# A change to a kernel

A Trainium2 kernel in Tile. Each change is traced through the code before it is run; then its result is given, and at the end why.

## The inputs

From the reference program:

~~~python
D_MODEL = 1024
BATCH = 1
SEQ = 1024
DEPTH = 1
HEAD_DIM = 64
N_HEADS = 4
BRANCH_W = N_HEADS * HEAD_DIM
N_BRANCH = 4
Q_BLOCK = 128
CMP_BLOCK = 32
SEL_BLOCK = 64
SEL_TOPK = 16
NSA_WINDOW = 512
SWA_WINDOW = 128
SWA_KV_HEADS = 2
RET_CHUNK = 128
RMS_EPS = 1e-6
LN_EPS = 1e-5
NEG_INF = -1e30
TINY = 1e-30
FORCED_SCORE = 1e4
IN_WIDTHS = (
    BRANCH_W, 6 * HEAD_DIM, 3 * N_HEADS, BRANCH_W,
    BRANCH_W, SWA_KV_HEADS * HEAD_DIM, SWA_KV_HEADS * HEAD_DIM, BRANCH_W,
    BRANCH_W, BRANCH_W, BRANCH_W, BRANCH_W,
    BRANCH_W, BRANCH_W, BRANCH_W, BRANCH_W,
)
IN_W = sum(IN_WIDTHS)
IN_OFFSETS = tuple(int(v) for v in np.cumsum(IN_WIDTHS)[:-1])
D_MIX = D_MODEL
D_CONF = D_MIX // 4
D_ATT = D_MIX // 4
D_SC = D_MIX // 4
D_POOL = D_MIX - D_CONF - D_ATT - D_SC
N_ATT_HEADS = D_ATT // HEAD_DIM
CONF_KERNEL = 31
SC_KERNEL = 3
POOL_WINDOWS = (2, 4, 8, 16)
N_POOL_GROUPS = len(POOL_WINDOWS)
POOL_GROUP_DIM = D_POOL // N_POOL_GROUPS
D_FF = 4 * D_MODEL
def setup_inputs(seed=0):
    out = dict(first_inputs(seed))
    for name, value in second_inputs(seed + 1).items():
        if name != "x":
            out[name + "_2"] = value
    return out
def setup_inputs(seed=0):
    import zlib
    import numpy as np
    out = dict(_drawn_inputs(seed))
    spreads = {}
    factors = {'b_ada': 3.53,
     'norm_g': 3.641,
     'cmp_pos': 8.0,
     'sink': 200.0,
     'b_forget_2': 8.0,
     'conf_ln_g_2': 3.643,
     'conf_ln_b_2': 21.35,
     'pool_scale_2': 2.775,
     'g_ple_pre_2': 5.764}
    for name, (base, spread) in spreads.items():
        noise = np.random.default_rng([zlib.crc32(name.encode()), seed]).standard_normal(out[name].shape)
        drawn = base * np.exp(spread * noise) if base else spread * noise
        out[name] = jnp.asarray(drawn.astype(out[name].dtype))
    for name, factor in factors.items():
        out[name] = (out[name] * factor).astype(out[name].dtype)
    return out
~~~

## The kernel

This version passes the check below. Parts that the changes do not touch are left out, as marked.

~~~python
from contextlib import ExitStack
import numpy as np
import concourse.bass as bass
import concourse.tile as tile
from concourse import mybir
from concourse._compat import with_exitstack
F32 = mybir.dt.float32
F32R = mybir.dt.float32r
AF = mybir.ActivationFunctionType
ALU = mybir.AluOpType
AX = mybir.AxisListType
PSUM = bass.MemoryType.PSUM
DRAM = bass.MemoryType.DRAM
P = 128
S = 1024
D = 1024
NT = S // P
KC = D // P
NEG = -1e30
# ... lines 20 to 26 stand in the diff
    f = np.float32
    p = np.arange(P)[:, None]
    c = {}
    rel = p + 896 - np.arange(1024)[None, :]
    c["trel"] = np.where(rel >= 0, -rel, NEG)
    rel = p + 512 - np.arange(640)[None, :]
    c["wrel"] = np.where((rel >= 0) & (rel < 512), -rel, NEG)
    rel = p + 128 - np.arange(256)[None, :]
    b = np.where((rel >= 0) & (rel < 128), -rel, NEG)
    c["brel"], c["brel2"] = b[:, :128], b[:, 128:]
    t = (np.arange(NT)[None, :, None] * P + p[:, :, None])
    dist = t - (np.arange(32)[None, None, :] * 32 + 31)
    c["crel"] = np.where(dist >= 0, -dist, NEG).reshape(P, 256)
    lg = np.log(f(1.0) - np.asarray(2.0 ** (-5.0 - np.arange(4)), f)).astype(f)
    i = np.arange(P)
    diff = (i[None, :] - i[:, None]).astype(f)
    c["dm"] = np.concatenate([np.where(diff >= 0, np.exp(lg[h] * np.maximum(diff, 0)), 0) for h in range(4)], 1)
# ... lines 44 to 47 left out
    c["ident"] = np.eye(P)
# ... lines 49 to 59 left out
    for names in (_C1, _C2):
        a = np.concatenate([np.asarray(c[n], f) for n, _ in names], axis=1)
        assert a.shape == (P, sum(k for _, k in names))
        out.append(np.ascontiguousarray(a, f))
    return out
@with_exitstack
def hybrid_then_mix_kernel(ctx: ExitStack, tc, I, c1, c2, out, dbg=None, upto=99):
    nc = tc.nc
    ve, ac, po, pe, sy = nc.vector, nc.scalar, nc.gpsimd, nc.tensor, nc.sync
    dbg = dbg or {}
    main = ctx.enter_context(tc.tile_pool(name="main", bufs=1))
    ps = ctx.enter_context(tc.tile_pool(name="ps", bufs=1, space=PSUM))
    dram = ctx.enter_context(tc.tile_pool(name="dram", bufs=1, space=DRAM))
    NBLK, NW = _T["NBLK"], _T["NW"]
    uid = [0]
    cur = [main]
    def nm(s):
        uid[0] += 1
        return f"{s}_{uid[0]}"
    def blk(dt=F32, shape=(P, 1024)):
        return main.tile(list(shape), dt, name=nm("blk"), tag="blk", bufs=NBLK)
    def tmp(tag, n, bufs=2, dt=F32):
        return cur[0].tile([P, n], dt, name=nm(tag), tag=tag, bufs=bufs)
    def small(n, tag="sm", bufs=12):
        return main.tile([P, n], F32, name=nm(tag), tag=f"{tag}{n}", bufs=bufs)
    def bank(tag, bufs):
        return ps.tile([P, 512], F32, name=nm(tag), tag=tag, bufs=bufs)
    def mmb():
        return bank("mm", _T["MM"])
    def stb():
        return bank("s", _T["SB"])
    def trb():
        return bank("t", _T["TB"])
# ... lines 93 to 99 left out
    def copy(dst, src, eng, scale=None):
        if eng == "a":
            return ac.activation(dst, src, AF.Copy, scale=1.0 if scale is None else scale)
        if scale is None:
            return ve.tensor_copy(dst, src)
        return ve.tensor_scalar_mul(dst, src, scale)
    def sub_lo(lo, x, hi, eng="v", scale=1.0):
        if eng == "p":
            po.tensor_tensor(lo, x, hi.bitcast(F32), op=ALU.subtract)
        else:
            ve.scalar_tensor_tensor(out=lo, in0=x, scalar=scale, in1=hi.bitcast(F32), op0=ALU.mult, op1=ALU.subtract)
# ... lines 111 to 121 left out
    def split_w(w, raws, per, n, tag, bufs, hieng, loeng):
        for raw in raws:
            hi = main.tile([P, per, n], F32R, name=nm("wh"), tag=tag, bufs=bufs or NW)
            lo = main.tile([P, per, n], F32R, name=nm("wl"), tag=tag, bufs=bufs or NW)
# ... lines 126 to 129 left out
    def load_w(srcs, n, kc=KC, per=None, tag="w", bufs=None, hieng=None, loeng=None, dma=None):
        per = per or min(kc, 1024 // n)
        w = W()
        w.h, w.l, w.per = [], [], per
        raws = []
        for b in range(kc // per):
            raw = main.tile([P, per, n], F32, name=nm("wr"), tag=tag, bufs=bufs or NW)
            for src, c0 in srcs:
                (dma or sy).dma_start(raw[:, :, c0:c0 + src.shape[2]], src[:, b * per:(b + 1) * per, :])
            raws.append(raw)
            if len(raws) == _T["SG"] or b == kc // per - 1:
                split_w(w, raws, per, n, tag, bufs, hieng, loeng)
                raws = []
        w.hi = lambda k, c0, c1: w.h[k // per][:, k % per, c0:c1]
        w.lo = lambda k, c0, c1: w.l[k // per][:, k % per, c0:c1]
        return w
    def kview(ap):
        return ap.rearrange("(k p) n -> p k n", p=P)
    class A:
        def __init__(self, nk=KC):
            self.nk = nk
            self.h = [[None] * ((nk + 1) // 2) for _ in range(2)]
            self.l = [[None] * ((nk + 1) // 2) for _ in range(2)]
        def alloc(self, half, kp):
            self.h[half][kp] = blk(F32R, (P, 2, 512))
            self.l[half][kp] = blk(F32R, (P, 2, 512))
        def hi(self, k, half, c0=0, c1=512):
            return self.h[half][k // 2][:, k % 2, c0:c1]
        def lo(self, k, half, c0=0, c1=512):
            return self.l[half][k // 2][:, k % 2, c0:c1]
    def mm3(dst, items):
        n = len(items)
        for i, (sh, sl, mh, ml) in enumerate(items):
            pe.matmul(dst, sh, mh, start=(i == 0), stop=False)
            pe.matmul(dst, sh, ml, start=False, stop=False)
            last = pe.matmul(dst, sl, mh, start=False, stop=(i == n - 1))
        return last
    pend = []
    def later(n, fn):
        pend.append([n, fn])
    convs = []
    def conv_steps(n):
        for _ in range(n):
# ... lines 173 to 177 left out
    def product_done(last):
        conv_steps(_T["CPP"])
        due = []
        for e in pend:
            e[0] -= 1
            if e[0] <= 0:
                due.append(e)
        for e in due:
            pend.remove(e)
            with tc.issue_after(last.ins):
                e[1]()
    def gemm_T(dst, w, c0, a, half, ks=None):
        return mm3(dst, [(w.hi(k, c0, c0 + P), w.lo(k, c0, c0 + P), a.hi(k, half), a.lo(k, half))
                         for k in (ks or range(a.nk))])
    def gemm_N(dst, a, t, w, c0, c1, ks=None):
        half, o = t // 4, (t % 4) * P
        return mm3(dst, [(a.hi(k, half, o, o + P), a.lo(k, half, o, o + P), w.hi(k, c0, c1), w.lo(k, c0, c1))
                  for k in (ks or range(a.nk))])
    def transpose(dst, src, ident):
        pe.transpose(dst, src, ident)
    def dump(name, ap):
        if name in dbg:
            sy.dma_start(dbg[name], ap)
    C2 = const_tile(c2, _C2, "c2")
    ident = C2["ident"]
    mhalf = main.tile([P, 8], F32, name="mhalf", tag="mhalf", bufs=1)
    ve.memset(mhalf[:], -0.5)
    vecs = [("c", I["c"], 0, 8), ("b_ada", I["b_ada"], 0, 16), ("norm_g", I["norm_g"], 0, 8),
            ("ln_g", I["conf_ln_g_2"], 0, 2), ("ln_b", I["conf_ln_b_2"], 0, 2), ("pool_scale", I["pool_scale_2"], 0, 2)]
    vrow = blk(F32, (P, P))
    ncol = 0
    for _, ap, o, n in vecs:
        ac.dma_start(vrow[ncol:ncol + n, :], ap[0:1, o * P:(o + n) * P].rearrange("o (k p) -> (o k) p", p=P))
        ncol += n
    vps = trb()
    transpose(vps[:, :ncol], vrow[:ncol, :], ident[:ncol, :ncol])
    cols = main.tile([P, ncol], F32, name="cols", tag="cols", bufs=1)
    ve.tensor_copy(cols[:], vps[:, :ncol])
    V = {}
    o = 0
    for name, _, _, n in vecs:
        V[name] = cols[:, o:o + n]
        o += n
    def rstd_of(dst, ss, n, eps, m=1):
        ve.tensor_scalar(dst, ss, 1.0 / n, eps, op0=ALU.mult, op1=ALU.add)
        po.tensor_tensor(dst, dst, mhalf[:, :m], op=ALU.pow)
    def sumsq(dst, src, scr):
        ac.activation(scr, src, AF.Square, accum_out=dst)
    def row_bcast(ap, n, tag=None):
# ... lines 227 to 234 stand in the diff
        if prev[0] is None:
            d = sy.dma_start(dst, src)
        else:
            with tc.issue_after(prev[0].ins):
                d = sy.dma_start(dst, src)
        prev[0] = d
        return d
    w_ada = kview(I["w_ada"][0])
    w_in = kview(I["w_in"][0])
    hT = A()
    xin, xT = [None] * NT, {}
    def x_load(half):
        for t in range(4 * half, 4 * half + 4):
            xin[t] = blk()
            load(xin[t][:], x[t * P:(t + 1) * P, :])
    def x_norm(half):
        for t in range(4 * half, 4 * half + 4):
            xt = xin[t]
            ss = small(1)
            scr = cur[0].tile([P, 1024], F32, name=nm("scr"), tag="scr", bufs=1)
            sumsq(ss[:], xt[:], scr[:])
            r = small(1)
            rstd_of(r[:], ss[:], D, 1e-6)
# ... lines 258 to 279 stand in the diff
        dma_start = staticmethod(load)
    sc = main.tile([P, 8], F32, name="sc", tag="sc", bufs=1)
# ... lines 282 to 319 stand in the diff
                ve.scalar_tensor_tensor(out=uk, in0=wk, scalar=sc[:, k:k + 1], in1=uk, op0=ALU.mult, op1=ALU.add)
        return u
# ... lines 322 to 370 stand in the diff
    def const_group(c0, names):
        t = cur[0].tile([P, 1024], F32, name=nm("cst"), tag="cst", bufs=2)
        n = sum(k for _, k in _C1 if _ in names)
        ac.dma_start(t[:, :n], c1[:, c0:c0 + n])
        o = 0
        for nme, k in _C1:
            if nme in names:
                C1[nme] = t[:, o:o + k]
                o += k
        return t
    def z_group(a, w, evac, ms=(0, 1)):
        for half in range(2):
            z_half(a, w, half, evac, ms)
    def z_half(a, w, half, evac, ms=(0, 1)):
        for m in ms:
            b = mmb()
            last = gemm_T(b[:], w, m * P, a, half)
            evac(b, m, half)
            product_done(last)
    def tok_group(a, w, n, extra, put, ex=None):
        for t in range(NT):
            b = mmb()
            gemm_N(b[:, :n + extra], a, t, w, 0, n + extra)
            put(t, b[:, :n])
            if extra:
                copy(ex[:, t, :], b[:, n:n + extra], "v")
    class Y:
# ... lines 398 to 400 left out
        def pair(self):
            self.y.append(blk())
        def hi(self, k, half, c0=0, c1=512):
            return self.h[k][:, half * 512 + c0:half * 512 + c1]
        def lo(self, k, half, c0=0, c1=512):
            return self.l[k][:, half * 512 + c0:half * 512 + c1]
        def put(self, p, i, o_):
            join(self.y[p][:, i * P:(i + 1) * P], o_)
        def gate(self, p):
            c0 = self.cz + p * P
            w = load_w([(w_in[:, :, c0:c0 + P], 0)], P)
            self.h.append(blk(F32R))
            self.l.append(blk(F32R))
            def evac(b, m, half):
                y = self.y[p][:, half * 512:(half + 1) * 512]
                t = tmp("tz", 512)
                ac.activation(t[:], b[:], AF.Tanh, scale=0.5)
                ve.scalar_tensor_tensor(out=t[:], in0=t[:], scalar=1.0, in1=b[:], op0=ALU.add, op1=ALU.mult)
                po.tensor_tensor(y, y, t[:], op=ALU.mult)
                copy(self.hi(p, half), y, "a")
                sub_lo(self.lo(p, half), y, self.hi(p, half), "v")
            for half in range(2):
                z_half(hT, w, half, evac, (0,))
    fillers = []
    def fill(n=1):
        for _ in range(n):
            if fillers:
                fillers.pop(0)()
    pre_d, pre_todo = {}, [(b, g) for b in _T["PREO"] for g in range(4)]
    def pre(n=1):
        for b_, g in pre_todo[:n]:
            wm = kview(I["w_merge"][0, b_])
            w = load_w([(wm[:, :, g * 256:(g + 1) * 256], 0)], 256)
            for half in range(2):
                for m in range(2):
                    b = mmb()
                    last = gemm_T(b[:], w, m * P, hT, half)
                    t = tmp("tz", 512)
                    ac.activation(t[:], b[:], AF.Tanh, scale=0.5)
                    d = dram.tile([P, 512], F32, name=nm("pre"), tag=nm("pre"), bufs=1)
                    sy.dma_start(d[:], t[:])
                    pre_d[b_, 2 * g + m, half] = d
                    product_done(last)
        del pre_todo[:n]
# ... lines 445 to 450 stand in the diff
        v = [blk(F32, (P, 4, 256)), blk(F32, (P, 4, 256))]
        tok_group(hT, w, 256, 12, lambda t, b: copy(v[t // 4][:, t % 4, :], b, pick("vev", "av")), gate[:])
        g2 = gate[:].rearrange("p a b -> p (a b)")
# ... lines 454 to 459 stand in the diff
                             C1["xi"][:, p * P:(p + 1) * P].unsqueeze(1).to_broadcast([P, NT, P]), op=ALU.mult)
        R = [None, None]
        y = Y(3468)
        for p in range(2):
            y.pair()
        yT = y.y
        Rt = blk(F32, (P, 4, P))
        po.memset(Rt[:], 0.0)
        Rb = [[Rt[:, 2 * p + q, :] for q in range(2)] for p in range(2)]
        for n in range(NT):
            cs = slice(n * P, (n + 1) * P)
            vn = v[n // 4][:, n % 4, :]
            ops = obk()
            sTs = []
            for hh in range(2):
                sps = stb()
                r = slice(hh * 64, hh * 64 + 64)
                for p in range(2):
                    pe.matmul(sps[:, p * P:(p + 1) * P], kT[p][r, cs], qT[p][r, cs], start=True, stop=True)
                sT = cur[0].tile([P, 256], F32, name=nm("Pm"), tag="Pm", bufs=_T["PM"])
                ve.tensor_tensor(sT[:].rearrange("a (p i) -> a p i", p=2), sps[:, :256].rearrange("a (p i) -> a p i", p=2),
                                 C1["dm"].rearrange("a (p h i) -> a h p i", p=2, h=2)[:, hh], op=ALU.mult)
                sTs.append(sT)
# ... lines 483 to 489 left out
            if n < NT - 1:
                tp = trb()
                for p in range(2):
                    transpose(tp[:, p * P:(p + 1) * P], kT[p][:, cs], ident)
                kz = cur[0].tile([P, 256], F32, name=nm("kz"), tag="ty256", bufs=2)
                ve.tensor_mul(kz[:], tp[:, :256], C1["zeta"])
                for p in range(2):
# ... lines 497 to 499 left out
                    for hh in range(2):
                        r = slice(hh * 64, hh * 64 + 64)
                        if n == 0:
                            copy(Rn[r, r], u[r, r], "a")
                        else:
                            ve.scalar_tensor_tensor(out=Rn[r, r], in0=R[p][r, r], scalar=C2["gch"][r, p:p + 1],
                                                    in1=u[r, r], op0=ALU.mult, op1=ALU.add)
                    R[p] = Rn
            st = cur[0].tile([P, 4, 6], F32, name=nm("dst6"), tag="dst6", bufs=2)
            mv = cur[0].tile([P, 4, 2], F32, name=nm("dmv"), tag="dmv", bufs=2)
            for h in range(4):
                ve.bn_stats(st[:, h, :], ops[:, h * 64:(h + 1) * 64])
                ve.bn_aggr(mv[:, h, :], st[:, h, :])
            rs = small(4)
            ve.tensor_scalar(rs[:], mv[:, :, 1], 1e-5, None, op0=ALU.add)
            po.tensor_tensor(rs[:], rs[:], mhalf[:, :4], op=ALU.pow)
            yt = cur[0].tile([P, 256], F32, name=nm("Pm"), tag="Pm", bufs=_T["PM"])
            for h in range(4):
                ve.tensor_scalar(yt[:, h * 64:(h + 1) * 64], ops[:, h * 64:(h + 1) * 64], mv[:, h, 0:1], rs[:, h:h + 1],
                                 op0=ALU.subtract, op1=ALU.mult)
            tp = trb()
            for p in range(2):
                transpose(tp[:, p * P:(p + 1) * P], yt[:, p * P:(p + 1) * P], ident)
            for p in range(2):
                copy(yT[p][:, cs], tp[:, p * P:(p + 1) * P], "a", 0.5)
            if n in _T["PRE"]:
                pre()
        for p in range(2):
            y.gate(p)
        return y
    def q_stack(tiles, b, half, scales):
        cs = slice(half * 512, (half + 1) * 512)
        for hh in range(2):
            r, x_ = slice(hh * 64, hh * 64 + 64), slice(64 - hh * 64, 128 - hh * 64)
            copy(tiles[hh][r, cs], b[r, :], "a", scales[hh])
            sub_lo(tiles[hh][x_, cs], b[r, :], tiles[hh][r, cs], "v", scales[hh])
    def k_stack(kh, kl, b, half):
        cs = slice(half * 512, (half + 1) * 512)
        for hh in range(2):
            r, x_ = slice(hh * 64, hh * 64 + 64), slice(64 - hh * 64, 128 - hh * 64)
            copy(kh[hh][r, cs], b[r, :], "a")
            sub_lo(kl[r, cs], b[r, :], kh[hh][r, cs], "v")
            copy(kh[hh][x_, cs], b[r, :], "a")
    def k_dup(kh, kl, b, half, r):
        cs = slice(half * 512, (half + 1) * 512)
        x_ = slice(64 - r.start, 128 - r.start)
        for s_ in (r, x_):
            copy(kh[s_, cs], b[r, :], "a")
            sub_lo(kl[s_, cs], b[r, :], kh[s_, cs] if s_ == r else kh[r, cs], "v")
    def scores(qs, kh, kl, i, lo, hh, full, diag=None):
        n = i - lo + 1
        for c0 in range(0, n, 4):
            w = min(4, n - c0) * P
            ks = slice((lo + c0) * P, (lo + c0) * P + w)
            b = stb()
            qc = slice(i * P, (i + 1) * P)
            pe.matmul(b[:, :w], qs[:, qc], kh[:, ks], start=True, stop=False)
            last = diag is not None and c0 + w // P == n
            if full:
                pe.matmul(b[:, :w], qs[:, qc], kl[:, ks], start=False, stop=not last)
            else:
                r = slice(hh * 64, hh * 64 + 64)
                pe.matmul(b[:, :w], qs[r, qc], kl[r, ks], start=False, stop=not last)
            if last:
                pe.matmul(b[:, w - P:w], diag[0][:], diag[1][:], start=False, stop=True)
            yield b, c0 * P, w
    def pv(dst, Pm, n, lo, v, start=True, stop=True):
        for c0 in range(0, n, 4):
            w = min(4, n - c0)
            tp = trb()
            for j in range(w):
                transpose(tp[:, j * P:(j + 1) * P], Pm[:, (c0 + j) * P:(c0 + j + 1) * P], ident)
            PT = cur[0].tile([P, 4, 2, P], F32R, name=nm("PT"), tag="PT", bufs=_T["PTB"])
# ... lines 573 to 586 left out
    def softmax_pair(i, lo, qs, kh, kl, full, bias, slopes, heads, sink=None, weight=None, diag=None, new=None):
# ... lines 588 to 648 left out
        for half in range(2):
# ... lines 650 to 666 left out
    def branch_b():
# ... lines 668 to 682 left out
        def tile_of(p, i, qs):
            kh, kl = kd[p]
            o_ = obk()
            lo = max(0, i - 1)
            bias = cb[:, (1 - (i - lo)) * P:256]
# ... lines 688 to 692 left out
        return attend(y, lambda p: q_pair(908, p), tile_of, _T["FB"])
    def branch_a():
# ... lines 695 to 699 left out
        tp = trb()
# ... lines 701 to 707 left out
        z_group(hT, w, evac, ms=(0,))
# ... lines 709 to 722 left out
        for j, src in enumerate((kc2, vc2)):
# ... lines 724 to 729 left out
        ve.scalar_tensor_tensor(out=h2, in0=t[:64, :64], scalar=1.0, in1=hid[0:64, :64], op0=ALU.add, op1=ALU.mult)
# ... lines 731 to 756 left out
        def tile_of(p, i, qs):
# ... lines 758 to 790 left out
            lo = max(0, i - 4)
            Pw = softmax_pair(i, lo, qs, [kw[0]] * 2, [kw[1]] * 2, True,
                               [C1["wrel"][:, (4 - (i - lo)) * P:]] * 2, nsl, hd, weight=gw(2), new=blk if _T["PWB"] else None)
            for hh in range(2):
                dst = o_[:, hh * 256:(hh + 1) * 256]
# ... lines 796 to 800 left out
        return attend(y, lambda p: q_pair(0, p), tile_of, _T["FA"])
    def branch_c():
# ... lines 803 to 820 left out
        def tile_of(p, i, ops):
# ... lines 822 to 824 left out
            for hh in range(2):
# ... lines 826 to 835 left out
                (ve if hh else po).tensor_tensor(be[:, :n - 1], be[:, :n - 1], f[:, 1:n], op=ALU.mult)
                pv(o_[:, hh * 256:(hh + 1) * 256], be, i + 1, 0, v[0].at(2 * p + hh))
            y.put(p, i, o_)
        return attend(y, setup, tile_of, _T["FC"])
    acc_d = [[[dram.tile([P, 512], F32, name=f"acc{b}_{m}_{q}", tag=f"acc{b}_{m}_{q}", bufs=1) for q in range(2)]
              for m in range(KC)] for b in range(3)]
    gT = A()
    def merge(bi, y, step):
        wm = kview(I["w_merge"][0, bi])
        wb = kview(I["w_br"][0, bi])
        wbr = [None]
        def group(g):
            w = None
            if (bi, 2 * g, 0) not in pre_d:
                w = load_w([(wm[:, :, g * 256:(g + 1) * 256], 0)], 256)
            if g % 2 == 0:
                wbr[0] = load_w([(wb[:, :, g * 256:(g + 2) * 256], 0)], 512, kc=2, tag="w")
            for half in range(2):
                for m in range(2):
                    k = 2 * g + m
                    acc = tmp("acc", 512)
                    if step:
                        sy.dma_start(acc[:], acc_d[step - 1][k][half][:])
                    t = tmp("tz", 512)
                    if w is None:
                        sy.dma_start(t[:], pre_d[bi, k, half][:])
                    else:
                        gp = mmb()
                        gemm_T(gp[:], w, m * P, hT, half)
                        ac.activation(t[:], gp[:], AF.Tanh, scale=0.5)
                    bp = mmb()
                    gemm_T(bp[:], wbr[0], (g % 2) * 256 + m * P, y, half)
                    if step == 0:
                        ve.scalar_tensor_tensor(out=acc[:], in0=t[:], scalar=1.0, in1=bp[:], op0=ALU.add, op1=ALU.mult)
                    else:
                        ve.scalar_tensor_tensor(out=t[:], in0=t[:], scalar=1.0, in1=bp[:], op0=ALU.add, op1=ALU.mult)
                        po.tensor_tensor(acc[:], t[:], acc[:], op=ALU.add)
                    if step == 3:
                        if m == 0:
                            gT.alloc(half, g)
                        copy(gT.hi(k, half), acc[:], "a", 0.5)
                        sub_lo(gT.lo(k, half), acc[:], gT.hi(k, half), "v", 0.5)
                    else:
# ... lines 879 to 887 stand in the diff
    if upto <= 1:
        return
    merge(3, yd, 0)
    ya = branch_a()
    fill(4)
    for pq in range(2):
        for hf in range(2):
            dump(f"ya_{pq}_{hf}", ya.hi(pq, hf).bitcast(F32))
    if upto <= 3:
        return
    merge(0, ya, 1)
    yc = branch_c()
    fill(4)
    for pq in range(2):
        for hf in range(2):
            dump(f"yc_{pq}_{hf}", yc.hi(pq, hf).bitcast(F32))
# ... lines 904 to 908 left out
    for k in range(8):
        for hf in range(2):
            dump(f"mg_{k}_{hf}", gT.hi(k, hf).bitcast(F32))
    if upto <= 4:
        return
    att1.close()
    x2_d = [dram.tile([P, 1024], F32, name=f"x2_{t}", tag=f"x2_{t}", bufs=1) for t in range(NT)]
    h2_d = [dram.tile([P, 1024], F32, name=f"h2_{t}", tag=f"h2_{t}", bufs=1) for t in range(NT)]
    def to_T(dst, t, xn):
        half, o = t // 4, (t % 4) * P
        if t % 4 == 0:
            for kp in range(4):
                dst.alloc(half, kp)
        for g in range(2):
            tp = trb()
            for q in range(4):
                transpose(tp[:, q * P:(q + 1) * P], xn[:, (4 * g + q) * P:(4 * g + q + 1) * P], ident)
            for kp in (2 * g, 2 * g + 1):
                src = tp[:, (kp - 2 * g) * 256:(kp - 2 * g) * 256 + 256].rearrange("p (k t) -> p k t", k=2)
                copy(dst.h[half][kp][:, :, o:o + P], src, "a")
                sub_lo(dst.l[half][kp][:, :, o:o + P], src, dst.h[half][kp][:, :, o:o + P], "v")
    def ot(n=1024, bufs=3, tag="ot"):
        return cur[0].tile([P, n], F32, name=nm(tag), tag=f"{tag}{n}", bufs=bufs)
    def pre_norm(src, gb, scr):
        ss = small(1)
        sumsq(ss[:], src, scr)
        r = small(1)
        rstd_of(r[:], ss[:], D, 1e-6)
        ve.scalar_tensor_tensor(out=scr, in0=src, scalar=r[:, 0:1], in1=gb, op0=ALU.mult, op1=ALU.mult)
        return scr
    def half_w(w_ap, n, in_blk):
        return load_w([(w_ap[:, :, n * 512:(n + 1) * 512], 0)], 512, **(dict(tag="blk", bufs=NBLK) if in_blk else {}))
    def out_phase(a, w, evac0, finish):
        for t in range(NT):
            for n in range(2):
                m = mmb()
                last = gemm_N(m[:], a, t, w[n], 0, 512)
# ... lines 946 to 949 left out
    xt = {}
    ph = ctx.enter_context(ExitStack())
    cur[0] = ph.enter_context(tc.tile_pool(name="out1", bufs=1))
# ... lines 953 to 971 left out
    def finish_out1(t):
        s_ = small(1)
# ... lines 974 to 976 left out
        X = row[t]
        ve.scalar_tensor_tensor(out=X[:], in0=X[:], scalar=r[:, 0:1], in1=fg[:], op0=ALU.mult, op1=ALU.mult)
# ... lines 979 to 981 left out
        xn = pre_norm(X[:], gp[:], ot(1024, 2, "xn")[:])
# ... lines 983 to 1009 left out
    first = [qk_group(0), conf_group(0)]
    for _, w, evac in first:
# ... lines 1012 to 1017 left out
    cur[0] = ph.enter_context(tc.tile_pool(name="att2", bufs=1))
    def xb(dt=F32, shape=(P, 1024)):
        return cur[0].tile(list(shape), dt, name=nm("xb"), tag="xb", bufs=2)
# ... lines 1021 to 1026 left out
        tp = trb()
# ... lines 1028 to 1036 left out
    for _, w, evac in first:
        z_half(hT2, w, 1, evac)
    qk, us = first[0][0], [first[1][0]]
# ... lines 1040 to 1070 left out
    ve.scalar_tensor_tensor(out=fe[:], in0=f2, scalar=-1.0, in1=f2, op0=ALU.mult, op1=ALU.min)
    ac.activation(fe[:], fe[:], AF.Exp)
    ac.activation(fe[:], fe[:], AF.Ln, bias=1.0)
    ve.scalar_tensor_tensor(out=f2, in0=f2, scalar=0.0, in1=fe[:], op0=ALU.min, op1=ALU.subtract)
    cF, lf, on = [cur[0].tile([4, 1024], F32, name=nm("Pm"), tag="Pm", bufs=_T["PM"]) for _ in range(3)]
    po.memset(on[:], 1.0)
    for g in range(2):
        tp = trb()
# ... lines 1079 to 1081 left out
    ve.tensor_tensor_scan(out=cF[:], data0=on[:], data1=lf[:], initial=0.0, op0=ALU.mult, op1=ALU.add)
# ... lines 1083 to 1092 left out
    def attention_pair(p, qk, work):
        qs, kh, kl = qk
        bias = [neg_c(2 * p), neg_c(2 * p + 1)]
        for half in range(2):
            for i in range(4 * half, 4 * half + 4):
                o_ = obk()
                Ps = softmax_pair(i, 0, qs, kh, [kl, kl], False, bias, C2["neg1"], [1.0, 1.0], diag=(identR, causR),
                                  new=blk if _T["PMB"] else None)
# ... lines 1101 to 1105 left out
                conv_steps(_T["CS"])
            work[half]()
    def conf_rest():
        wp = load_w([(kview(I["w_conf_pw_2"][0]), 0)], 256, kc=2)
        sa = A(2)
        for half in range(2):
            sa.alloc(half, 0)
            bk = [stb(), stb()]
            for q in range(4):
# ... lines 1115 to 1118 left out
                st = cur[0].tile([P, 6], F32, name=nm("cst6"), tag="cst6", bufs=2)
# ... lines 1120 to 1145 left out
        for half in range(2):
# ... lines 1147 to 1167 left out
    def pooling():
# ... lines 1169 to 1175 left out
        for m in range(2):
            g = gs[m]
            s0, s1 = g, blk()
# ... lines 1179 to 1210 left out
    works = dict(s0=lambda: short_conv(0), s1=lambda: short_conv(1), t=lambda: conv_steps(70), q=second_qk, p=pooling, c=conf_rest,
                 A=lambda: attention_pair(0, qk[0], [lambda: run(_T["WA"]), lambda: None]),
                 B=lambda: attention_pair(1, qk[1], [lambda: run(_T["WB"]), lambda: None]))
# ... lines 1214 to 1228 left out
    cur[0] = ph.enter_context(tc.tile_pool(name="out2", bufs=1))
# ... lines 1230 to 1232 left out
    def evac_out2(t, n, m):
# ... lines 1234 to 1238 left out
        scr = ot(512, 2, "scr")
        sumsq(ssq[t][:, n:n + 1], m[:], scr[:])
        ve.tensor_mul(row[t][:, cs], m[:], gpost[:, cs])
    def finish_out2(t):
        s_ = small(1)
# ... lines 1244 to 1246 left out
        X = xt[t]
        ve.scalar_tensor_tensor(out=X[:], in0=row[t][:], scalar=r[:, 0:1], in1=X[:], op0=ALU.mult, op1=ALU.add)
        sy.dma_start(h2_d[t][:], X[:])
        if "h2" in dbg:
            sy.dma_start(dbg["h2"][t * P:(t + 1) * P, :], X[:])
        xn = pre_norm(X[:], gpre[:], ot(1024, 2, "xn")[:])
        later(3, lambda: to_T(hn, t, xn))
    w_o = kview(I["w_out_2"][0])
    out_phase(mix, [half_w(w_o, 0, False), half_w(w_o, 1, True)], evac_out2, finish_out2)
    w_up, w_down = kview(I["w_up_2"][0]), kview(I["w_down_2"][0])
    def up_start(f):
        return A(4), [load_w([(w_up[:, :, f * 512 + g * 256:f * 512 + (g + 1) * 256], 0)], 256) for g in range(2)]
    def up_part(up, w, half, g):
        up.alloc(half, g)
        for m in range(2):
            b = mmb()
            last = gemm_T(b[:], w[g], m * P, hn, half)
# ... lines 1264 to 1267 left out
            copy(up.hi(k, half), r[:], "v")
            sub_lo(up.lo(k, half), r[:], up.hi(k, half), "v")
            product_done(last)
# ... lines 1271 to 1274 left out
    ph.close()
    if upto <= 7:
        return
    ph = ctx.enter_context(ExitStack())
    cur[0] = ph.enter_context(tc.tile_pool(name="mlp", bufs=1))
    def ple_weights(n):
        return half_w(kview(I["w_ple_gate_2"][0]), n, n == 0)
    def bcast2(ap):
        t = ot(1024, 2, "gb")
        ac.dma_start(t[:], ap)
        return t
    acc = [None] * NT
    hg = A()
    mpost = bcast2(I["g_mlp_post_2"].to_broadcast([P, 1024]))
    ppre = bcast2(I["g_ple_pre_2"].to_broadcast([P, 1024]))
    FB = 8
    def finish_mlp(t):
        X = blk()
        sy.dma_start(X[:], h2_d[t][:])
        ss = small(1)
        scr = ot(1024, 1, "xn")
        sumsq(ss[:], acc[t][:], scr[:])
        r = small(1)
        rstd_of(r[:], ss[:], D, 1e-6)
        ve.scalar_tensor_tensor(out=acc[t][:], in0=acc[t][:], scalar=r[:, 0:1], in1=mpost[:], op0=ALU.mult, op1=ALU.mult)
        po.tensor_tensor(acc[t][:], acc[t][:], X[:], op=ALU.add)
        if "h3" in dbg:
            sy.dma_start(dbg["h3"][t * P:(t + 1) * P, :], acc[t][:])
        xn = pre_norm(acc[t][:], ppre[:], scr[:])
        later(4, lambda: to_T(hg, t, xn))
    for f in range(FB):
        if f:
            up, w = up_start(f)
            for g in range(2):
                for half in range(2):
                    up_part(up, w, half, g)
        else:
            for g in range(2):
                up_part(up, w, 1, g)
        if f == FB - 1:
            w_ple = ple_weights(0)
        ws = [None, None]
        order = [(n, t) for n in range(2) for t in range(NT)] if f < FB - 1 else [(n, t) for t in range(NT) for n in range(2)]
        for n, t in order:
            if ws[n] is None:
                ws[n] = load_w([(w_down[:, 4 * f:4 * f + 4, n * 512:(n + 1) * 512], 0)], 512, kc=4)
            b = mmb()
            last = gemm_N(b[:], up, t, ws[n], 0, 512)
            cs = slice(n * 512, (n + 1) * 512)
            if f == 0:
                if acc[t] is None:
                    acc[t] = ot(1024, 8, "acc")
                copy(acc[t][:, cs], b[:], "v")
            else:
                ve.tensor_add(acc[t][:, cs], acc[t][:, cs], b[:])
# ... lines 1330 to 1337 stand in the diff
        cs = slice(n * 512, (n + 1) * 512)
        if n == 0:
            row[t] = blk()
            xt[t] = blk()
            sy.dma_start(xt[t][:], proj_d[t][:])
        r = row[t][:, cs]
        e = xt[t][:, cs]
        ac.activation(r, m[:], AF.Tanh, scale=0.5)
        ve.scalar_tensor_tensor(out=r, in0=r, scalar=1.0, in1=e, op0=ALU.add, op1=ALU.mult)
        sumsq(ssq[t][:, n:n + 1], r, e)
    def finish_ple(t):
        s_ = small(1)
        ve.tensor_add(s_[:], ssq[t][:, 0:1], ssq[t][:, 1:2])
        r = small(1)
        rstd_of(r[:], s_[:], D, 1e-6)
        for n in range(2):
            cs = slice(n * 512, (n + 1) * 512)
            rw = row[t][:, cs]
            ve.scalar_tensor_tensor(out=rw, in0=rw, scalar=r[:, 0:1], in1=lpost[:, cs], op0=ALU.mult, op1=ALU.mult)
            (po if n else ve).tensor_tensor(rw, rw, acc[t][:, cs], op=ALU.add)
            sy.dma_start(out[t * P:(t + 1) * P, cs], rw)
    out_phase(hg, [w_ple, ple_weights(1)], evac_ple, finish_ple)
    ph.close()
_INS = ["x", "c", "w_ada", "b_ada", "norm_g", "w_in", "cmp_pos", "cmp_w1", "cmp_w2", "sink", "w_merge", "w_br", "w_out",
        "final_g", "p_2", "g_mix_pre_2", "w_in_2", "b_forget_2", "w_conf_dw_2", "conf_ln_g_2", "conf_ln_b_2",
        "w_conf_pw_2", "w_sc_2", "w_pool_2", "pool_scale_2", "w_out_2", "g_mix_post_2", "g_mlp_pre_2", "w_up_2",
        "w_down_2", "g_mlp_post_2", "g_ple_pre_2", "w_ple_gate_2", "w_ple_proj_2", "g_ple_post_2"]
def kernel(**inputs):
# ... lines 1366 to 1368 left out
    arrays, aps = {}, {}
    data = {name: np.ascontiguousarray(inputs[name]) for name in _INS}
    data["const_1"], data["const_2"] = _shape_constants()
    for name, a in data.items():
        arrays[f"in_{name}_dram"] = a
        aps[name] = nc.dram_tensor(f"in_{name}_dram", a.shape, mybir.dt.from_np(a.dtype), kind="ExternalInput").ap()
    out = nc.dram_tensor("out_0_dram", (1, S, D), F32, kind="ExternalOutput").ap()
    with tile.TileContext(nc, schedule_with_timeline_sim=True) as tc:
        hybrid_then_mix_kernel(tc, aps, aps["const_1"], aps["const_2"], out[0])
    r = _run(nc, [arrays], core_ids=[0])
    return r.results[0]["out_0_dram"]
~~~

## The check

Each version is built for the chip and then run in the instruction-level simulator with its race detector on. The run must end, and the outputs must be finite and agree with the reference within bounds. A version can fail by a data race, a semaphore race, a deadlock, NaN or inf, wrong values, a read of memory that it has not written, or a refusal by the build. The simulator fills memory that was never written with NaN and refuses most reads of bytes that still belong to an earlier tile. Tile gives a tile its slot at its first write; tiles of one tag take their slots in the order in which the code first writes them, while other ready work may be reordered; a deadlock over slots is found when the kernel is built.

## Change 1, to the kernel above

~~~diff
--- before.py
+++ after.py
@@ -20,7 +20,7 @@
 LOW = -3e38
 SLOPES = [2.0 ** -2, 2.0 ** -4, 2.0 ** -6, 2.0 ** -8]
 QS = 0.125
-_T = dict(PREO=(0, 2), PMB=0, PWB=1, PM=3, SG=2, PRE=(1,), FA=("mmmm", "qg", "zg", "g"), FB=("m", "qm", "zm", "m"), FC=("m", "qm", "zm", "m"), NORM="v", NORM2="v", CP=5, CPS=(), CS=0, MM=2, SB=2, TB=3, OB=1, WHI="aaav", WLO="pv", PTH="a", NW=9, NBLK=31, PTB=2, CVB=1, XN=1, AS=(2, 4, 6, 7), CPP=4, CALT=1, WORK="s0 t A q B", WA="s1", WB="p c")
+_T = dict(W1=1, W2=3, AG=0, PREO=(0, 2), PMB=0, PWB=1, PM=3, SG=2, PRE=(), FA=("mmmm", "qg", "zg", "g"), FB=("m", "qm", "zm", "m"), FC=("m", "qm", "zm", "m"), NORM="v", NORM2="v", CP=5, CPS=(), CS=0, MM=2, SB=2, TB=3, OB=1, WHI="aaav", WLO="pv", PTH="a", NW=9, NBLK=31, PTB=2, CVB=1, XN=1, AS=(2, 4, 6, 7), CPP=4, CALT=1, WORK="s0 t A q B", WA="s1", WB="p c")
 _C1 = [("trel", 1024), ("wrel", 640), ("crel", 256), ("brel", 128), ("brel2", 128), ("dm", 512), ("xi", 256), ("zeta", 256)]
 _C2 = [("ident", 128), ("causal", 128), ("nsl", 4), ("isl", 4), ("valid", 1), ("gch", 2), ("invw", 2), ("icnt", 32), ("neg1", 2)]
 def _shape_constants():
@@ -227,8 +227,8 @@
         t = blk() if tag is None else main.tile([P, n], F32, name=nm(tag), tag=tag, bufs=1)
         ac.dma_start(t[:, :n], ap.to_broadcast([P, n]))
         return t
-    st = ctx.enter_context(ExitStack())
-    cur[0] = st.enter_context(tc.tile_pool(name="st", bufs=1))
+    start = ctx.enter_context(ExitStack())
+    cur[0] = start.enter_context(tc.tile_pool(name="st", bufs=1))
     x = I["x"][0]
     prev = [None]
     def load(dst, src):
@@ -258,22 +258,29 @@
             ve.tensor_scalar_mul(xt[:], xt[:], r[:, 0:1])
         for kp in range(4):
             xT[half, kp] = blk(F32, (P, 2, 512))
+            if half:
+                hT.alloc(half, kp)
             for j in range(2):
                 k = 2 * kp + j
                 tp = trb()
                 for q in range(4):
                     transpose(tp[:, q * P:(q + 1) * P], xin[4 * half + q][:, k * P:(k + 1) * P], ident)
-                copy(xT[half, kp][:, j, :], tp[:], "a")
-    def x_mod(half):
-        for kp in range(4):
+                if half:
+                    x_mod1(half, kp, j, tp[:])
+                else:
+                    copy(xT[half, kp][:, j, :], tp[:], "a")
+    def x_mod1(half, kp, j, src):
+        k = 2 * kp + j
+        a_, s_ = mod[:, 16 + k:17 + k], mod[:, k:k + 1]
+        dst = xT[half, kp][:, j, :]
+        ac.activation(hT.hi(k, half), src, AF.Identity, scale=a_, bias=s_)
+        ve.tensor_scalar(dst, src, a_, s_, op0=ALU.mult, op1=ALU.add)
+        sub_lo(hT.lo(k, half), dst, hT.hi(k, half), "vp"[j])
+    def x_mod(half, kps):
+        for kp in kps:
             hT.alloc(half, kp)
             for j in range(2):
-                k = 2 * kp + j
-                a_, s_ = mod[:, 16 + k:17 + k], mod[:, k:k + 1]
-                src = xT[half, kp][:, j, :]
-                ac.activation(hT.hi(k, half), src, AF.Identity, scale=a_, bias=s_)
-                ve.tensor_scalar(src, src, a_, s_, op0=ALU.mult, op1=ALU.add)
-                sub_lo(hT.lo(k, half), src, hT.hi(k, half), "vp"[j])
+                x_mod1(half, kp, j, xT[half, kp][:, j, :])
     def wcols(c0, n=256, dma=None):
         return load_w([(w_in[:, :, c0:c0 + n], 0)], n, dma=dma)
     class InOrder:
@@ -282,38 +289,18 @@
     ac.activation(sc[:], V["c"], AF.Tanh, scale=0.5)
     ve.scalar_tensor_tensor(out=sc[:], in0=sc[:], scalar=1.0, in1=V["c"], op0=ALU.add, op1=ALU.mult)
     ve.tensor_scalar_mul(sc[:], sc[:], 0.5)
-    proj_d = [dram.tile([P, 1024], F32, name=f"proj{t}", tag=f"proj{t}", bufs=1) for t in range(NT)]
-    pv_ = I["p_2"][0, 0].rearrange("(t p) n -> p t n", p=P)
-    pin = []
-    for half in range(2):
-        b = blk(F32, (P, 4, 256))
-        load(b[:], pv_[:, half * 4:half * 4 + 4, :])
-        pin.append(b)
-    wproj = load_w([(kview(I["w_ple_proj_2"][0]), 0)], 1024, kc=2, hieng="va", loeng="vp", dma=InOrder)
-    x_load(0)
-    first_w = wcols(2700, dma=InOrder)
-    pout = []
-    pT = A(2)
-    for half in range(2):
-        pT.alloc(half, 0)
-        for k in range(2):
-            tp = trb()
-            for q in range(4):
-                transpose(tp[:, q * P:(q + 1) * P], pin[half][:, q, k * P:(k + 1) * P], ident)
-            copy(pT.hi(k, half), tp[:], "a")
-            sub_lo(pT.lo(k, half), tp[:], pT.hi(k, half))
     ones = main.tile([P, 1], F32, name="ones", tag="ones", bufs=1)
     ve.memset(ones[:], 1.0)
     aps = obk()
     mod = main.tile([P, 24], F32, name="mod", tag="mod", bufs=1)
-    def ada(g):
-        u = [cur[0].tile([P, 512], F32, name=nm("adau"), tag="adau", bufs=8) for _ in range(2)]
+    def ada(g, new_u, new_w, dma):
+        u = new_u()
         for k in range(KC):
             if k % 2 == 0:
-                w = cur[0].tile([P, 2, 512], F32, name=nm("wada"), tag="wada", bufs=5)
-                load(w[:], w_ada[:, k:k + 2, g * 512:(g + 1) * 512])
+                w = new_w()
+                dma(w[:], w_ada[:, k:k + 2, g * 512:(g + 1) * 512])
             wk = w[:, k % 2, :]
-            uk = u[k % 2][:]
+            uk = u[:, k % 2, :]
             if k < 2:
                 ve.tensor_scalar_mul(uk, wk, sc[:, k:k + 1])
             else:
@@ -322,49 +309,43 @@
     def ada_sum(g, u):
         for m in range(4):
             for j in range(2):
-                pe.matmul(aps[:, g * 4 + m:g * 4 + m + 1], u[j][:, m * P:(m + 1) * P], ones[:], start=(j == 0), stop=(j == 1),
+                pe.matmul(aps[:, g * 4 + m:g * 4 + m + 1], u[:, j, m * P:(m + 1) * P], ones[:, 0:1], start=(j == 0), stop=(j == 1),
                           skip_group_check=True)
-        ve.tensor_add(mod[:, g * 4:g * 4 + 4], aps[:, g * 4:g * 4 + 4], V["b_ada"][:, g * 4:g * 4 + 4])
-    us = [ada(g) for g in range(4)]
-    for t in range(NT):
-        b = blk()
+        c = slice(g * 4, g * 4 + 4)
+        ve.tensor_add(mod[:, c], aps[:, c], V["b_ada"][:, c])
+        if g >= 2:
+            ve.scalar_tensor_tensor(out=mod[:, g * 4 + 8:g * 4 + 12], in0=mod[:, c], scalar=1.0,
+                                    in1=V["norm_g"][:, g * 4 - 8:g * 4 - 4], op0=ALU.add, op1=ALU.mult)
+    def st_tile(tag, bufs):
+        return lambda: cur[0].tile([P, 2, 512], F32, name=nm(tag), tag=tag, bufs=bufs)
+    x_load(0)
+    first = {}
+    for g in (0, 2, 1, 3):
+        if g == _T["W1"]:
+            first_w = wcols(2700, dma=InOrder)
+        if g == _T["W2"]:
+            second_w = wcols(2956, dma=InOrder)
+        first[g] = ada(g, st_tile("adau", 4), st_tile("wada", 5), load)
+        if g == 0:
+            x_norm(0)
+        ada_sum(g, first[g])
+        if g >= 2:
+            x_mod(0, range(2 * g - 4, 2 * g - 2))
+    if _T["W2"] == 4:
+        second_w = wcols(2956, dma=InOrder)
+    x_load(1)
+    gate_d = dram.tile([P, 1024], F32, name="gate_d", tag="gate_d", bufs=1)
+    att1 = ctx.enter_context(ExitStack())
+    def ada_gate():
+        bg = row_bcast(I["b_ada"][0:1, 2048:3072], 1024)
+        sq = tmp("tz", 512)
+        ve.memset(sq[:, :P], 1.0)
+        new = lambda: blk(F32, (P, 2, 512))
         for n in range(2):
+            u = ada(4 + n, new, new, sy.dma_start)
+            ve.tensor_add(u[:, 0, :], u[:, 0, :], u[:, 1, :])
             m = mmb()
-            last = gemm_N(m[:], pT, t, wproj, n * 512, n * 512 + 512)
-            copy(b[:, n * 512:(n + 1) * 512], m[:], "a", 0.5)
-        pout.append(b)
-        if t == _T["XN"]:
-            with tc.issue_after(last.ins):
-                x_norm(0)
-        for g in range(4):
-            if t == _T["AS"][g]:
-                with tc.issue_after(last.ins):
-                    ada_sum(g, us[g])
-    ve.scalar_tensor_tensor(out=mod[:, 16:24], in0=mod[:, 8:16], scalar=1.0, in1=V["norm_g"], op0=ALU.add, op1=ALU.mult)
-    x_load(1)
-    second_w = wcols(2956, dma=InOrder)
-    x_mod(0)
-    x_norm(1)
-    x_mod(1)
-    for t in range(NT):
-        load(proj_d[t][:], pout[t][:])
-    gate_d = dram.tile([P, 1024], F32, name="gate_d", tag="gate_d", bufs=1)
-    st.close()
-    att1 = ctx.enter_context(ExitStack())
-    cur[0] = att1.enter_context(tc.tile_pool(name="att1", bufs=1))
-    def ada_gate():
-        scb = blk(F32, (P, KC, P))
-        ve.tensor_copy(scb[:], sc[:].unsqueeze(2).to_broadcast([P, KC, P]))
-        bg = row_bcast(I["b_ada"][0:1, 2048:3072], 1024)
-        for n in range(2):
-            wg = []
-            for kp in range(4):
-                b = blk(F32, (P, 2, 512))
-                sy.dma_start(b[:], w_ada[:, 2 * kp:2 * kp + 2, 2048 + n * 512:2048 + (n + 1) * 512])
-                wg.append(b)
-            m = mmb()
-            for k in range(KC):
-                pe.matmul(m[:], scb[:, k, :], wg[k // 2][:, k % 2, :], start=(k == 0), stop=(k == KC - 1))
+            pe.matmul(m[:], sq[:, :P], u[:, 0, :], start=True, stop=True)
             ve.tensor_add(bg[:, n * 512:(n + 1) * 512], m[:], bg[:, n * 512:(n + 1) * 512])
         sy.dma_start(gate_d[:], bg[:])
     C1 = {}
@@ -445,6 +426,12 @@
     def branch_d():
         qT, kT = [blk(), blk()], [blk(), blk()]
         for half in range(2):
+            if half:
+                x_norm(1)
+                start.close()
+                cur[0] = att1.enter_context(tc.tile_pool(name="att1", bufs=1))
+                if _T["AG"] == 0:
+                    ada_gate()
             z_half(hT, first_w, half, lambda b, m, half: copy(qT[m][:, half * 512:(half + 1) * 512], b[:], "a", QS))
             z_half(hT, second_w, half, lambda b, m, half: copy(kT[m][:, half * 512:(half + 1) * 512], b[:], "v"))
         w = load_w([(w_in[:, :, 3212:3468], 0), (w_in[:, :, 640:652], 256)], 268, per=2)
@@ -454,6 +441,8 @@
         ac.activation(g2, g2, AF.Tanh, scale=0.5)
         ve.tensor_scalar(g2, g2, 0.5, 0.5, op0=ALU.mult, op1=ALU.add)
         const_group(2176, ("dm", "xi", "zeta"))
+        if _T["AG"] == 1:
+            ada_gate()
         qx = [blk(), blk()]
         for p in range(2):
             po.tensor_tensor(qx[p][:].rearrange("p (n i) -> p n i", i=P), qT[p][:].rearrange("p (n i) -> p n i", i=P),
@@ -879,9 +868,10 @@
                         sy.dma_start(acc_d[step][k][half][:], acc[:])
         for g in range(4):
             fillers.append(lambda g=g: group(g))
-    gate = cur[0].tile([P, 8, 12], F32, name="agate", tag="agate", bufs=1)
+    gate = main.tile([P, 8, 12], F32, name="agate", tag="agate", bufs=1)
     yd = branch_d()
-    ada_gate()
+    if _T["AG"] == 2:
+        ada_gate()
     for pq in range(2):
         for hf in range(2):
             dump(f"yd_{pq}_{hf}", yd.hi(pq, hf).bitcast(F32))
@@ -1313,6 +1303,19 @@
                 up_part(up, w, 1, g)
         if f == FB - 1:
             w_ple = ple_weights(0)
+            proj, pT = {}, A(2)
+            pv_ = I["p_2"][0, 0].rearrange("(t p) n -> p t n", p=P)
+            for half in range(2):
+                b = blk(F32, (P, 4, 256))
+                sy.dma_start(b[:], pv_[:, half * 4:half * 4 + 4, :])
+                pT.alloc(half, 0)
+                for k in range(2):
+                    tp = trb()
+                    for q in range(4):
+                        transpose(tp[:, q * P:(q + 1) * P], b[:, q, k * P:(k + 1) * P], ident)
+                    copy(pT.hi(k, half), tp[:], "a")
+                    sub_lo(pT.lo(k, half), tp[:], pT.hi(k, half))
+            wproj = load_w([(kview(I["w_ple_proj_2"][0]), 0)], 1024, kc=2, tag="blk", bufs=NBLK)
         ws = [None, None]
         order = [(n, t) for n in range(2) for t in range(NT)] if f < FB - 1 else [(n, t) for t in range(NT) for n in range(2)]
         for n, t in order:
@@ -1330,16 +1333,20 @@
             product_done(last)
             if f == FB - 1 and n == 1:
                 finish_mlp(t)
-    if upto <= 8:
-        return
+    for t in range(NT):
+        proj[t] = blk()
+        for n in range(2):
+            m = mmb()
+            last = gemm_N(m[:], pT, t, wproj, n * 512, n * 512 + 512)
+            copy(proj[t][:, n * 512:(n + 1) * 512], m[:], "a", 0.5)
+            product_done(last)
     lpost = bcast2(I["g_ple_post_2"].to_broadcast([P, 1024]))
     ssq = [cur[0].tile([P, 2], F32, name=f"sst{t}", tag=f"sst{t}", bufs=1) for t in range(NT)]
     def evac_ple(t, n, m):
         cs = slice(n * 512, (n + 1) * 512)
         if n == 0:
             row[t] = blk()
-            xt[t] = blk()
-            sy.dma_start(xt[t][:], proj_d[t][:])
+            xt[t] = proj[t]
         r = row[t][:, cs]
         e = xt[t][:, cs]
         ac.activation(r, m[:], AF.Tanh, scale=0.5)
~~~

### Trace

1. The hunks in diff order.
   - `_T`: adds `W1=1, W2=3, AG=0`; `PRE=()`; `NBLK=31`, `NW=9`, `MM=2` and `TB=3` stay.
   - `st` becomes `start`, the same pool under a new stack name.
   - `x_norm`/`x_mod1`/`x_mod`: half 1 is modulated straight from a "t" PSUM bank; half 0 goes by kp ranges.
   - Start: the p_2 projection and `proj_d` are removed; `ada` takes allocators, and `u` is one `[P,2,512]` tile ("adau" 4, "wada" 5, or "blk").
   - `ada_sum`: also writes `mod[:,16:24]` piecewise.
   - `ada_gate`: sums on VectorE, then one ones-matmul.
   - `branch_d`: calls `x_norm(1)`, `start.close()`, opens att1, calls `ada_gate()`.
   - `agate`: moves to `main`, 8*12*4 = 384 bytes per partition.
   - Last MLP trip: loads p_2, builds `pT` and `wproj`, all in "blk".
   - After the MLP: eight `proj[t] = blk()`, used by `evac_ple` in place of a DRAM read.

2. Is `mod` written before each read? Trips are g = 0, 2, 1, 3. After g=0, `mod[:,0:4]` holds the shift for k 0..3. At g=2, c = 8:12 and the output is 16:20 with `norm_g` columns 0:4; then `x_mod(0, range(0,2))` reads scale 16..19 and shift 0..3. g=1 writes 4:8. g=3 writes 12:16 and 20:24 with `norm_g` 4:8, then kps 2,3 read scale 20..23 and shift 4..7. Each column is written first, under the name read.

3. Are operands in `x_mod1` for half 1 legal? `src = tp[:]` is PSUM, read by ScalarE and VectorE. The GpSimd form comes in `sub_lo(hT.lo(k, half), dst, ...)`, whose inputs are `dst` in xT and hT.hi, both SBUF. The Trainium skill's PSUM page says GpSimd cannot touch PSUM, and here it does not. The two engines reading the same bank are ordered by the framework's bank-level dependencies.

4. Does the `ada_sum` accumulation survive sharing one bank? Each column gets `start=(j == 0)` directly followed by its `j == 1` matmul. A later start clears bits only, not the finished data. The split sum over `u[:, j, ...]` is the old one with a new layout.

5. Is `ada_gate` the same arithmetic? `u[:,0,:]` plus `u[:,1,:]` holds, per partition, the sum over k of w times sc. The `sq[:, :P]` ones matmul sums partitions and gives that sum in every output row. `bg` is then added, as before. `sq` is memset before use. The bias slice 2048:3072 is unchanged.

6. Does "blk" fit in the start phase? Before `x_norm(1)`: hT half 0 takes 8, the second xin 4, qT and kT 4, giving 16; xT of half 0 is spent. `x_norm(1)` adds xT 4 and hT 8, reaching 28 of 31. `ada_gate` follows with `bg` 1, `u` 2 and streaming weights, while xin and xT (8) die as their readers finish. Persistent then is 16+4+1+2 = 23, so this moves forward. `x_norm(1)` takes its `scr` from `cur[0]`, still the "st" pool, before `start.close()`.

7. Last MLP trip, f = 7. What is held in "blk"?
   - `up = A(4)`: two halves, two kp, h and l: 8 tiles. `up_part` for f=7 is complete before the new code, so `hn` (16) dies there.
   - `w_ple = ple_weights(0)`: `in_blk` is true, kc=8, per = 1024//512 = 2, so 4 raws, with 4 hi and 4 lo kept: 8.
   - New `pT = A(2)`: one kp per half, h and l: 4. The two `b` tiles die after their transposes.
   - New `wproj`: n=1024, per=1, two raws, then 2 hi and 2 lo kept: 4.
   - Total kept: 8+8+4+4 = 24. `acc` is allocated by `ot` under an "acc" tag of its own, so it adds nothing.

8. Now `hg` is filled in the same loop. The order is t outer, n inner. `finish_mlp(0)` queues `later(4, lambda: to_T(hg, t, xn))`, due four products later, at t=2, n=1. `to_T(hg, 0)` first-writes 8 tiles: 24+8 = 32 against 31. Is that already stuck? `up` half 0 (4 tiles) is still needed by t=3, whose matmuls need only "w" weights and an mm bank. They can run ahead of the waiting write, and then 4 slots come free. So half 0 is delayed, not dead.

9. Half 1: `finish_mlp(4)` queues its transpose, due after t=6, n=1. `to_T(hg, 4)` first-writes 8 more tiles, the last being `l[1][3]`. Even with all of `up` released after t=7, the holders are `w_ple` 8, `pT` 4, `wproj` 4, `hg` 16 = 32. There are 31 slots. Short-lived X tiles are not counted, and X for t=6 and t=7 come later in first-write order.

10. Can any of those 32 be released without the 32nd slot?
   - `w_ple` is read in `out_phase(hg, [w_ple, ...])` for every t, including half 1 of `hg`, and its evacuation needs `row[t] = blk()`, which is later still.
   - `hg` tiles are read by the same phase. Its half 0 products also write mm banks behind the projection's.
   - `pT` and `wproj` are read by the projection loop. Its `copy(proj[t]...)` is the first write of a "blk" tile, `proj[0]`, and tiles of one tag are first written in code order. So `proj[0]` comes after `l[1][3]`, X6 and X7.
   - Without copies, only two projection products fit in the two mm banks. `pT` half 0 needs eight products and `wproj` all sixteen.
   Nothing frees a slot. The 32nd tile waits for the projection or the PLE phase, and both wait for it.

11. Did the old code have this? It kept `w_ple` 8 and `hg` 16 = 24 at that point, with `proj` in DRAM and `pT`/`wproj` dead since the start. The new 8 are exactly what crosses 31.

12. The remaining place, `xt[t] = proj[t]`, has its writer in the projection copy, with the factor 0.5 retained. Its values are sound but it is never reached.

13. Weighing: the start rewrite holds up. The slot cycle at the end depends on counts, not timing: 32 long-lived tiles of one tag on 31 slots, with every release behind a later first write. The build should find it. The forecast is a deadlock.

Verdict before the run: it deadlocks (chance of passing: 4 in 100).

### Result

The version deadlocked.

~~~text
DeadlockException: Deadlock detected!
Tile gb_3433_19057 (needed by I-19058, InstDMACopy from kernel.py::1274) is waiting for a slot of tag 'gb1024' of pool 'mlp' (bufs=2); all of that tag's slots are held by gb_2803_14537, gb_2804_14539.
Tile mm_3411_18921 (needed by I-18922, InstMatmult from kernel.py::163) is waiting for a slot of tag 'mm' of pool 'ps' (bufs=2); all of that tag's slots are held by mm_3406_18886, mm_3407_18894.
Tile blk_3386_18788 (needed by I-18806, InstTensorScalarPtr from kernel.py::110) is waiting for a slot of tag 'blk' of pool 'main' (bufs=31); all of that tag's slots are held by blk_3286_18339, blk_3287_18340, blk_3291_18357, blk_3292_18358, blk_3331_18525, blk_3332_18526, blk_3333_18527, blk_3334_18528, blk_3335_18529, blk_3336_18530, blk_3337_18531, blk_3338_18532, blk_3379_18781, blk_3380_18782, blk_3381_18783, blk_3382_18784, blk_3383_18785, blk_3384_18786, blk_3385_18787, wh_3275_18317, wh_3277_18321, wh_3281_18329, wh_3283_18333, wh_3297_18377, wh_3299_18381, wl_3276_18318, wl_3278_18322 [cut]
If the tiles on a line above must be live at the same time, raise bufs= for their tag or give some of them another tag.
  line 1383, in kernel: with tile.TileContext(nc, schedule_with_timeline_sim=True) as tc:
~~~

## Trying a fix

Steps 7 to 10 found it: blk_3386_18788 is the 32nd long-lived "blk" tile, with 31 slots held (list cut); the mm and gb1024 lines follow. A repair must release pT and wproj before hg, and store the eight proj tiles outside "blk", because w_ple, hg and proj alone make 32.

~~~diff
--- before.py
+++ after.py
@@ -1304,5 +1304,6 @@
         if f == FB - 1:
             w_ple = ple_weights(0)
-            proj, pT = {}, A(2)
+            proj_d = [dram.tile([P, 1024], F32, name=f"proj{t}", tag=f"proj{t}", bufs=1) for t in range(NT)]
+            pT = A(2)
             pv_ = I["p_2"][0, 0].rearrange("(t p) n -> p t n", p=P)
             for half in range(2):
@@ -1317,4 +1318,12 @@
                     sub_lo(pT.lo(k, half), tp[:], pT.hi(k, half))
             wproj = load_w([(kview(I["w_ple_proj_2"][0]), 0)], 1024, kc=2, tag="blk", bufs=NBLK)
+            for t in range(NT):
+                pb = blk()
+                for n in range(2):
+                    m = mmb()
+                    last = gemm_N(m[:], pT, t, wproj, n * 512, n * 512 + 512)
+                    copy(pb[:, n * 512:(n + 1) * 512], m[:], "a", 0.5)
+                    product_done(last)
+                sy.dma_start(proj_d[t][:], pb[:])
         ws = [None, None]
         order = [(n, t) for n in range(2) for t in range(NT)] if f < FB - 1 else [(n, t) for t in range(NT) for n in range(2)]
@@ -1334,11 +1343,4 @@
             if f == FB - 1 and n == 1:
                 finish_mlp(t)
-    for t in range(NT):
-        proj[t] = blk()
-        for n in range(2):
-            m = mmb()
-            last = gemm_N(m[:], pT, t, wproj, n * 512, n * 512 + 512)
-            copy(proj[t][:, n * 512:(n + 1) * 512], m[:], "a", 0.5)
-            product_done(last)
     lpost = bcast2(I["g_ple_post_2"].to_broadcast([P, 1024]))
     ssq = [cur[0].tile([P, 2], F32, name=f"sst{t}", tag=f"sst{t}", bufs=1) for t in range(NT)]
@@ -1347,5 +1349,6 @@
         if n == 0:
             row[t] = blk()
-            xt[t] = proj[t]
+            xt[t] = blk()
+            sy.dma_start(xt[t][:], proj_d[t][:])
         r = row[t][:, cs]
         e = xt[t][:, cs]
~~~

During the projection up 8, w_ple 8, pT 4 and wproj 4 hold 24 of 31 slots, leaving 7 for staging. Each staged tile is freed by its store, and pT and wproj end before hg is written. The last phase again keeps 24 and streams its rows, as the passing kernel did. No projection write now waits on hg. The risk left is a fault in the rewritten start that the failed build kept from running; its values and orders recount well. Chance of passing: 88 in 100.

The patched version passed the check.

The pass confirms that the slot cycle is gone and that the rewritten start gives values within bounds; the patched version was not run on a chip. The patch cures the fault and keeps the projection in the last MLP trip. It gives up holding the result on chip: `proj_d` and its store and load return. No run tested the DRAM store apart from the move, so only the count argues for it. The statement that a repair must do both is stricter than the count: giving `w_ple` another tag, if SBUF had room for it, would also leave fewer than 32 long-lived tiles when `hg` is written, and that was not tried.

## Why change 1 failed

By the check's stated rule, tiles of one tag are first written in code order, so a release that depends on a later first write of that tag cannot help an earlier one. The kernel above was protected because its projection was finished at the start and parked in `proj_d`. Only `w_ple` 8 and `hg` 16 were then long-lived at the end, 24 of 31, and the rest streamed through the remaining slots.

On a chip. The build stops while the instructions are being ordered, so no program exists and nothing reaches a chip.

The trace in hindsight. The forecast was right, and steps 7 to 10 decided it. The result settles step 8's doubt: the message lists all eight tiles of `hg` half 0, `blk_3331` to `blk_3338`, as holding slots, so that half was only delayed. The failed build ran nothing, so the values and orders of steps 2 to 5 were first tested by the patched version, whose pass agrees with them.

The trace stops at the first cycle. It does not add `w_ple` 8, `hg` 16 and `proj` 8, which make 32 even with `pT` and `wproj` gone, so freeing those two earlier would not have been enough with `proj` still in "blk". The counts of steps 7 to 9 use printed lines; the call of the evacuation in `out_phase`, on which step 10 leans, stands in left-out lines.

To carry over. When a change puts more long-lived weights, operands or results into a shared tag, for instance by moving a producer late, add up every tile of that tag that must coexist, and check whether each release waits on a later first write under the same tag.
